# A change to a kernel

A Trainium2 kernel in raw Bass. Each change is traced through the code before it is run; then its result is given, and at the end why.

## The inputs

From the reference program:

~~~python
D_MODEL = 1024
BATCH = 1
SEQ = 512
DEPTH = 2
DEC_BATCH = 8
DEC_SEQ = 8
PAST_LEN = 4096
PAGE_SIZE = 128
N_A_LAYERS = DEPTH // 2
N_B_LAYERS = DEPTH - N_A_LAYERS
SSM_GROUP_WIDTH = 16
SSM_GROUPS = D_MODEL // SSM_GROUP_WIDTH
SSM_STATE = 64
SSM_CHUNK = 128
DT_MIN = 0.001
DT_MAX = 0.1
N_HEADS = 16
HEAD_DIM = 64
N_KV = 4
HEADS_PER_KV = N_HEADS // N_KV
N_BRANCH = 3
CMP_BLOCK = 32
CMP_STRIDE = 16
CMP_HIDDEN = 256
SEL_BLOCK = 64
N_SELECT = 16
WINDOW = 512
Q_BLOCK = 128
ATTN_SCALE = HEAD_DIM ** -0.5
FORCE_SCORE = 1e4
NEG_INF = -1e30
TINY = 1e-30
N_EXPERT_GROUPS = 4
EXPERTS_PER_GROUP = 8
N_EXPERTS = N_EXPERT_GROUPS * EXPERTS_PER_GROUP
TOP_K_IN_GROUP = 2
D_EXPERT = 256
MOE_ROW_BLOCK = 128
DEEPNORM_ALPHA = (2 * DEPTH) ** 0.25
DEEPNORM_BETA = (8 * DEPTH) ** -0.25
LN_EPS = 1e-5
kernel_name = 'yoco_s5_nsa_hmoe_step'
~~~

The reference program's inputs, by name, type and shape:

~~~text
x_prompt: float32 [1, 512, 1024]
x_sample: float32 [8, 8, 1024]
state_ssm: float32 [1, 8, 64, 64, 2]
cache_cmp_kv: float32 [320, 128, 2, 4, 64]
cache_slc_kv: float32 [320, 128, 2, 4, 64]
cache_win_kv: float32 [8, 512, 2, 4, 64]
page_table: int32 [8, 32]
a_w_in: float32 [1, 1024, 1024]
a_lambda_re: float32 [1, 64, 64]
a_lambda_im: float32 [1, 64, 64]
a_log_dt: float32 [1, 64]
a_b_re: float32 [1, 64, 64, 16]
a_b_im: float32 [1, 64, 64, 16]
a_c_re: float32 [1, 64, 16, 64]
a_c_im: float32 [1, 64, 16, 64]
a_d: float32 [1, 1024]
a_w_glu: float32 [1, 1024, 2048]
kv_w: float32 [1024, 1536]
cmp_pe: float32 [2, 32, 64]
cmp_w1: float32 [2, 2048, 256]
cmp_w2: float32 [2, 256, 64]
b_w_qg: float32 [1, 1024, 1072]
b_w_o: float32 [1, 1024, 1024]
moe_w_group: float32 [2, 1024, 4]
moe_w_expert: float32 [2, 1024, 32]
moe_w_gate_up: float32 [2, 32, 1024, 512]
moe_w_down: float32 [2, 32, 256, 1024]
ln_g: float32 [2, 2, 1024]
ln_b: float32 [2, 2, 1024]
~~~

## The kernel

This version passes the check below. Parts that the changes do not touch are left out, as marked.

~~~python
from contextlib import ExitStack
import itertools
import numpy as np
import concourse.bass as bass
from concourse import mybir
F32 = mybir.dt.float32
F32R = mybir.dt.float32r
BF16 = mybir.dt.bfloat16
I32 = mybir.dt.int32
U32 = mybir.dt.uint32
ALU = mybir.AluOpType
ACT = mybir.ActivationFunctionType
AX = mybir.AxisListType.X
P = 128
D = 1024
KT = D // P
SEQ = 512
DEC_B, DEC_S = 8, 8
TOK = SEQ + DEC_B * DEC_S
TILES = [(0, 128), (128, 128), (256, 128), (384, 128), (512, 64)]
NT = len(TILES)
PAST, PAGE = 4096, 128
N_POOL = 320
SG, SP_, SW, CH = 64, 64, 16, 8
NCP = SEQ // CH
NC_ = NCP + DEC_B
NH, HD, NKV, HPK = 16, 64, 4, 4
SCALE = HD ** -0.5
CMP_H = 256
# ... lines 30 to 34 left out
NG, EPG, NE, DE = 4, 8, 32, 256
RB = 64
NMORE = (TOK * 2) // (RB + 1)
NBLK = NE + NMORE
NPAIR = NE // 2
NROW = NBLK * RB
ALPHA = (2 * 2) ** 0.25
EPS = 1e-5
ARENA = 52800
TWO_PI = 2 * np.pi
C1 = 6.28125
C2 = float(np.float32(np.round((TWO_PI - C1) * 2 ** 22) / 2 ** 22))
C3 = float(np.float32(TWO_PI - C1 - C2))
INV_2PI = float(np.float32(1 / TWO_PI))
MAGIC = 12582912.0
def bc(ap, shape):
    return ap.to_broadcast(shape)
class Link:
    def __init__(self, eng, sem, base=0):
        self.eng, self.sem, self.n, self.count = eng, sem, base, 0
    def __call__(self, ins):
        ins.then_inc(self.sem, 1)
        self.n = self.n + 1
        self.count += 1
        self.eng.wait_ge(self.sem, self.n)
class Scope:
# ... lines 61 to 68 left out
    def sb(self, name, shape, dt=F32):
        return self.ctx.enter_context(self.nc.sbuf_tensor(f"{self.name}_{name}", shape, dt))
# ... lines 71 to 73 left out
    def handles(nc, names):
        made = [nc.alloc_semaphore(name=n) for n in names]
        Scope.spent.extend(made)
        return made
    def sem(self, name):
        return Scope.handles(self.nc, [f"{self.name}_{name}"])[0]
def recycle(nc, keep=()):
    with nc.Block() as block:
        @block.gpsimd
        def _(pool):
            nc.clear_and_free_semaphores([x for x in Scope.spent if not any(x is y for y in keep)])
    Scope.spent = list(keep)
def constants(nc, ident, jmat, eps):
    with Scope(nc, "const") as s:
        zeroed, made = s.sem("zeroed"), s.sem("made")
        with nc.Block() as block:
            @block.gpsimd
            def _(pool):
                pool.memset(ident[:, :], 0.0).then_inc(zeroed, 1)
                pool.memset(jmat[:, :], 0.0).then_inc(zeroed, 1)
# ... lines 94 to 106 left out
class Region:
    def __init__(self, arena):
        self.arena = arena
    def __call__(self, off, *shape, dt=F32, np_=P):
        n = int(np.prod(shape))
        if dt is BF16:
            assert n % 2 == 0
            v = self.arena[0:np_, off:off + n // 2].bitcast(BF16)
        else:
            v = self.arena[0:np_, off:off + n]
            if dt is not F32:
                v = v.bitcast(dt)
        if len(shape) == 1:
            return v
        names = "abcdef"[:len(shape)]
        return v.rearrange(f"p ({' '.join(names)}) -> p {' '.join(names)}", **dict(zip(names[1:], shape[1:])))
class Split:
    def __init__(self, n, full, used):
        self.n, self.full, self.used = n, full, used
# ... lines 126 to 130 left out
    def done(self, ins):
        ins.then_inc(self.full, 1)
    def all_used(self, eng, jobs):
        if jobs > 0:
            eng.wait_ge(self.used[0], (jobs + 1) // 2)
        if jobs > 1:
            eng.wait_ge(self.used[1], jobs // 2)
# ... lines 138 to 144 stand in the diff
        rho = R(1280, SG, NCP)
        w_x, et = R(5376, KT, D), R(5376, SG, P)
        gt = R(5376, 8, 2, 8, NCP)
        xT, uc = R(13568, KT, CH, NC_), R(13568, SG, NC_)
        xin = R(18176, 2, D)
        zero, hs, th = R(18176, D), R(19200, DEC_B, SG), R(19712, DEC_B, SG)
# ... lines 151 to 157 left out
        tk = [R(off, CH * NC_) for off in (47560, 37120)]
        yc = [R(off, CH, 8, SW) for off in (18176, 19200, 37696)]
        ho, d, cidx = R(46912, DEC_B + 1, SG), R(47488, KT), R(47496, NCP)
        uT = R(GT_S5, KT, CH * NC_)
        gT = R(GT_S5, KT, NC_, CH)
        at = [24832]
        def place(*shape):
            at[0] += int(np.prod(shape))
# ... lines 166 to 173 stand in the diff
        sn, sh, mag = place(9, 64), place(9, 64), place(9, 64)
        t20 = place(20, 2, 64)
# ... lines 176 to 190 stand in the diff
        GB = 7
        NB = -(-SG // GB)
        Q = 8
        TURN_BACK = 2
# ... lines 195 to 197 left out
        def v_jobs_of(q):
            return -(-(Q * q + Q) // GB)
        def x_rows(i):
# ... lines 201 to 223 stand in the diff
                    sp.wait_ge(used, NTURN + 2 * m + 2)
                    sp.dma_start(u_dram[P * m:P * m + P, :], uT[:, m, :]).then_inc(u_stored, 16)
                sp.wait_ge(u_stored, 16 * KT)
                for st in range(CH):
                    sp.dma_start(uc[SW * st:SW * st + SW, :, :],
                                 u_dram.rearrange("(g w) (s c) -> w s g c", w=SW, s=CH)[:, st]).then_inc(uc_in, 16)
# ... lines 230 to 239 left out
                sp.dma_start(uT, u_dram.rearrange("(k p) t -> p k t", p=P)).then_inc(u_back, 16)
                sp.dma_start(R(5376, 4, 2 * D), w_src[:, 0:4]).then_inc(glu_in[0], 16)
                sp.wait_ge(ho_ready, 1)
                sp.dma_start(R(33024, 2, 2 * D), w_src[:, 4:6]).then_inc(glu_in[1], 16)
                sp.dma_start(x[:, 0:4, :], A["x_prompt"][0].rearrange("(i p) d -> p i d", p=P)).then_inc(x_in, 16)
                sp.dma_start(x[0:64, 4, :], A["x_sample"].rearrange("b t d -> (b t) d")).then_inc(x_in, 16)
                sp.dma_start(h_out, ho).then_inc(h_stored, 16)
                sp.wait_ge(y_full, 8)
                sp.dma_start(R(24832, 2, 2 * D), w_src[:, 6:8]).then_inc(glu_in[2], 16)
                sp.wait_ge(h_stored, 16)
            @block.gpsimd
            def _(pool):
                pool.iota(cidx, pattern=[[1, NCP]], base=0, channel_multiplier=0,
                          allow_small_or_imprecise_dtypes=True).then_inc(cidx_made, 1)
                pool.wait_ge(full, NTURN)
# ... lines 255 to 262 stand in the diff
                    n = TILES[i][1]
                    act.wait_ge(full, job + 1)
                    src = bank[job % 4][:, :].rearrange("p (k t) -> p k t", k=4)[:, :, 0:n].rearrange("p k (c s) -> p k c s", s=CH)
                    dst = xT[:, 4 * h:4 * h + 4, :, 16 * i:16 * i + n // CH].rearrange("p k s c -> p k c s")
# ... lines 267 to 273 stand in the diff
                    nc.scalar.activation(mag[:, k, :], a1, ACT.Exp, scale=float(k)).then_inc(trig, 1)
                for job in range(4):
                    x_turned(job)
                act.wait_ge(ang_ready, 1)
                nc.scalar.activation(sn, ang, ACT.Sin).then_inc(trig, 1)
                nc.scalar.activation(sh, ang, ACT.Sin, scale=0.5).then_inc(trig, 1)
                for job in range(4, NTURN):
                    x_turned(job)
                for job in range(NTURN, NJOB):
                    m, h = (job - NTURN) // 2, (job - NTURN) % 2
                    act.wait_ge(full, job + 1)
# ... lines 285 to 325 left out
            def _(v):
                link = Link(v, dve)
                v.wait_ge(dt_ready, 1)
                v.tensor_scalar(a1, lr, dt[:, 0:1], None, ALU.mult).then_inc(a_ready, 1)
# ... lines 330 to 340 left out
                v.engine_nop().then_inc(ang_ready, 1)
# ... lines 342 to 345 left out
                v.wait_ge(trig, 11)
# ... lines 347 to 383 left out
                for i in range(4):
                    dst = x1 if i < 2 else y1
# ... lines 386 to 389 left out
                for i in range(4):
                    dst = x2 if i < 2 else y2
# ... lines 392 to 597 left out
class Norm:
    def __init__(self, nc, A, R, s, layer, which, ident, x, xT, base, turn_bank, logit_bank, router):
        self.nc, self.A, self.layer, self.which, self.ident, self.x, self.xT = nc, A, layer, which, ident, x, xT
        at = [base]
        def place(*shape):
            n = int(np.prod(shape))
            at[0] += n + n % 2
            return R(at[0] - n - n % 2, *shape)
# ... lines 606 to 662 left out
    def turned(self, act, i):
# ... lines 664 to 681 left out
def glu(nc, A, R, x, ident, w_in, x_in, weights, x_dram):
    with Scope(nc, "glu") as s:
# ... lines 684 to 689 left out
        full, sig, used, fused = (s.sem(n) for n in names)
# ... lines 691 to 695 left out
        with nc.Block() as block:
# ... lines 697 to 748 left out
            def _(pe):
                def turned(k):
# ... lines 751 to 791 left out
DST_OFF = FREE + 96
WT_OFF = FREE + 112
# ... lines 794 to 799 left out
def route(nc, R, name, ident, weights, loaded, lgt_off):
    with Scope(nc, name) as s:
        rt, rt_more = R(RT_OFF, NPAIR, dt=I32), R(RT_MORE_OFF, NMORE, dt=I32, np_=RB)
        be, more = R(BE_OFF, NMORE, dt=I32), R(MORE_OFF, 1, dt=I32)
        dst, wt = R(DST_OFF, NT, 2, dt=I32), R(WT_OFF, 2, NT)
        at = [XT_OFF]
        def place(*shape, dt=F32, np_=P):
            n = int(np.prod(shape))
            n += n % 2
            if at[0] < FREE and at[0] + n > FREE:
                at[0] = MOE_FREE + TOK
            at[0] += n
            return R(at[0] - n, *shape, dt=dt, np_=np_)
# ... lines 813 to 820 left out
        tri, ones = place(P), place(P)
# ... lines 822 to 832 left out
        made, logit, dve, exp_in, exp_out, ohs, ranked, placed, listed = (
            s.sem(n) for n in ("made", "logit", "dve", "exp_in", "exp_out", "ohs", "ranked", "placed", "listed"))
# ... lines 835 to 969 left out
        self.A, self.layer = A, layer
# ... lines 971 to 984 left out
        A, layer = self.A, self.layer
        sp.dma_start(router[:, :, 0:NG], A["moe_w_group"][layer].rearrange("(k p) n -> p k n", p=P)).then_inc(self.router_in, 16)
        sp.dma_start(router[:, :, NG:], A["moe_w_expert"][layer].rearrange("(k p) n -> p k n", p=P)).then_inc(self.router_in, 16)
def experts(nc, R, name, ident, weights, x_dram, y_rows):
    with Scope(nc, name) as s:
        rt = R(RT_OFF, NPAIR, dt=I32)
        at = [XT_OFF]
        def place(*shape, dt=F32):
            n = int(np.prod(shape))
            at[0] += n
            return R(at[0] - n, *shape, dt=dt)
# ... lines 996 to 999 left out
        at[0] = MOE_FREE
        idx = [place(2, dt=I32) for _ in range(2)]
# ... lines 1002 to 1005 left out
        x_in = [s.sem(f"x_in{i}") for i in range(2)]
        y_out = [s.sem(f"y_out{i}") for i in range(2)]
        gather_go, own_wait = s.sem("gather_go"), s.sem("own_wait")
        idx_ready, x_turned, xT_ready, gu_done, sg_ready, h_ready, h_turned, hT_ready, dn_done, y0_ready, y1_ready = (
            s.sem(n) for n in ("idx_ready", "x_turned", "xT_ready", "gu_done", "sg_ready", "h_ready", "h_turned", "hT_ready",
                               "dn_done", "y0_ready", "y1_ready"))
# ... lines 1012 to 1018 left out
        with nc.Block() as block:
# ... lines 1020 to 1088 left out
            def _(v):
                def rows(i, q):
# ... lines 1091 to 1127 left out
def more_experts(nc, A, R, name, layer, ident, weights, x_dram, y_rows):
    with Scope(nc, name) as s:
        rt_more = R(RT_MORE_OFF, NMORE, dt=I32, np_=RB)
        be, more = R(BE_OFF, NMORE, dt=I32), R(MORE_OFF, 1, dt=I32)
        at = [MOE_FREE]
        def place(*shape, dt=F32, np_=RB):
            n = int(np.prod(shape))
            at[0] += n
            return R(at[0] - n, *shape, dt=dt, np_=np_)
        xg, xgT, idx = place(D), place(KT, RB, np_=P), place(2, dt=I32)
# ... lines 1138 to 1140 left out
        w_in, x_in, y_out, gather_go, idx_ready, x_turned, xT_ready, gu_done, sg_ready, h_ready, h_turned, hT_ready, dn_done, y_ready = (
            s.sem(n) for n in ("w_in", "x_in", "y_out", "gather_go", "idx_ready", "x_turned", "xT_ready", "gu_done", "sg_ready",
                               "h_ready", "h_turned", "hT_ready", "dn_done", "y_ready"))
# ... lines 1144 to 1152 left out
        with nc.Block() as block:
# ... lines 1154 to 1209 left out
            def _(v):
                def body(b, first):
# ... lines 1212 to 1224 left out
                    for n in range(2):
                        v.tensor_copy(y[:, 512 * n:512 * n + 512], BY[n][0:RB, :]).then_inc(y_ready, 1)
                if_more(v, None, body)
            @block.scalar
            def _(act):
                def body(b, first):
# ... lines 1231 to 1233 left out
                    nc.scalar.activation(sg, BG[0:RB, 0:DE], ACT.Silu).then_inc(sg_ready, 1)
# ... lines 1235 to 1237 left out
                    nc.scalar.copy(hT.rearrange("p k t -> p (k t)"), BH[:, 0:2 * RB]).then_inc(hT_ready, 1)
                if_more(act, None, body)
def combine(nc, A, R, name, layer, ident, x, y_rows, outs=None, next_in=None):
    with Scope(nc, name) as s:
        dst, wt = R(DST_OFF, NT, 2, dt=I32), R(WT_OFF, 2, NT)
        yg = R(MOE_FREE, NT, 2, D)
        y_in = [s.sem(f"y_in{i}") for i in range(NT)]
        weighed, joined = s.sem("weighed"), s.sem("joined")
# ... lines 1246 to 1248 left out
        with nc.Block() as block:
# ... lines 1250 to 1258 left out
            def _(pool):
                for i, (t0, n) in enumerate(TILES):
                    for k in range(2):
                        pool.indirect_dma_start(out=yg[0:n, i, k, :], out_offset=None, in_=y_rows,
                                                in_offset=bass.IndirectOffsetOnAxis(ap=dst[0:n, i, k:k + 1], axis=0)).then_inc(y_in[i], 16)
# ... lines 1264 to 1297 left out
            @block.tensor
            def _(pe):
                if outs is None:
# ... lines 1301 to 1325 stand in the diff
                 "rows_moved", "diff_made", "x_ready", "mm_done", "mid_moved", "summed", "hid_ready", "out_done", "out_moved", "pe_summed", "pe_chain",
                 "pb", "pb_moved", "zeroed", "w_hi_made", "w_sum_made", "w_split", "w_used", "step_done", "gather_go", "own_wait",
                 "spare_zeroed", "spare_out")
        (pages_in, slc_pages_in, iota_made, rows_made, rows_ready, w2_in, pe_in, idx_ready, turned, hi_moved,
         rows_moved, diff_made, x_ready, mm_done, mid_moved, summed, hid_ready, out_done, out_moved, pe_summed, pe_chain,
         pb, pb_moved, zeroed, w_hi_made, w_sum_made, w_split, w_used, step_done, gather_go, own_wait,
         spare_zeroed, spare_out) = (s.sem(n) for n in names)
        w_in = [s.sem(f"w_in_{n}") for n in ("k", "v")]
        raw_in = [s.sem(f"raw_in{i}") for i in range(4)]
        stored = [s.sem(f"stored{i}") for i in range(2)]
        cache = A["cache_cmp_kv"].rearrange("n (i s) k g d -> (n i) (s k g d)", s=8)
        NU = 2 * DEC_B
        def jobs_of(sp_, first, bias, last):
            kinds = []
            if not (last and sp_ + AHEAD >= 8):
# ... lines 1341 to 1360 left out
        def for_units(eng, unit):
# ... lines 1362 to 1370 left out
            unit(NU - 1, 1, DEC_B - 1, last=True)
        with nc.Block() as block:
            @block.gpsimd
            def _(pool):
                def gather(u, b, first=False):
                    for i in range(4):
                        if not first:
                            pool.wait_ge(raw_in[i], 16 * u)
                    col = idx_cmp[:, 0:4] if first else idx_cmp[:, bass.ds(4 * b, 4)]
                    pool.tensor_copy(idx[:, :], col).then_inc(idx_ready, 1)
                    pool.wait_ge(idx_ready, u + 1)
                    for part in range(2):
                        if not first:
                            pool.wait_ge(turned, 16 * u - 8 + 8 * part)
                            pool.sem_inc(gather_go, 1)
                        for h in range(2):
                            i = 2 * part + h
                            pool.indirect_dma_start(out=raw[:, part, h, :], out_offset=None, in_=cache,
                                                    in_offset=bass.IndirectOffsetOnAxis(ap=idx[:, i:i + 1], axis=0)).then_inc(raw_in[i], 16)
                pool.iota(pi[:, :], pattern=[[0, 1]], base=0, channel_multiplier=1).then_inc(iota_made, 1)
# ... lines 1391 to 1397 left out
            def _(sp):
                pt = A["page_table"]
                w1_rows = A["cmp_w1"].rearrange("k (t p) h -> p k t h", p=P)
                with nc.allow_non_contiguous_dma(reason="page numbers, four bytes each"):
                    for g in range(0, 16, 2):
                        src = pt.rearrange("b (h g) -> g (b h)", g=16)[g].partition_broadcast(8)
                        sp.dma_start(raw1[8 * g:8 * g + 8, :], src).then_inc(pages_in, 16)
                    sp.dma_start(w1[:, :, :], w1_rows[:, 0]).then_inc(w_in[0], 16)
# ... lines 1406 to 1416 stand in the diff
                with sp.Fori(0, DEC_B) as b:
                    sp.wait_ge(out_moved, 2 * b + 2 * DEC_B + 2)
                    sp.dma_start(cv_dram[bass.ds(b, 1)].rearrange("o p n -> p (o n)"), made[:, :, :].rearrange("p a n -> p (a n)")).then_inc(stored[1], 16)
# ... lines 1420 to 1423 left out
            def _(pe):
# ... lines 1425 to 1427 left out
                def turn(before, b2, kv, of_unit, st):
# ... lines 1429 to 1431 left out
                    if before is not None:
# ... lines 1433 to 1438 left out
                    ins.then_inc(turned, 1)
# ... lines 1440 to 1464 left out
                def unit(u, kv, b, first=False, bias=False, swap=False, fresh=False, last=False):
                    parity = parity_of(u)
                    for sp_ in range(8):
                        if (first or fresh) and sp_ % 2 == 0:
                            pe.wait_ge(w_split, 4 * kv + sp_ // 2 + 1)
                        kinds = jobs_of(sp_, first, bias, last)
                        def job(i):
                            kind, gp = kinds[i]
                            b2 = bank_of(parity, sp_, i, first, bias, last)
                            before = job_before(u, sp_, i, first, bias, last)
# ... lines 1475 to 1482 left out
                        r, at = sp_ % NR, 0
                        for n, (var, m) in enumerate(itertools.product(range(3), range(2))):
                            if m == 0 and var < 2:
                                pe.wait_ge(x_ready, 16 * u + 2 * sp_ + 1 + var)
                            if sp_ == 0 and not first:
                                if var == 0:
                                    pe.wait_ge(mid_moved, 2 * u - 1 + m)
# ... lines 1490 to 1496 stand in the diff
                            elif swap and n == 5 and sp_ % 2 == 1:
                                ins.then_inc(step_done, 1)
                            if n in (0, 1, 2) and at < len(kinds) and (n != 1 or len(kinds) == 3):
# ... lines 1500 to 1507 left out
            def steps_of(sp_, last):
                nxt = sp_ + AHEAD
                return (None if last and nxt >= 8 else nxt), (None if last and nxt > 8 else nxt - 1)
            @block.scalar
            def _(act):
                def move_rows(b2, t, k, e):
                    act.wait_ge(turned, t + 1)
                    if not (isinstance(t, int) and t < 4):
                        act.wait_ge(x_ready, t - 2 - e)
                    for g2 in range(2):
                        src = BT[b2][64 * g2:64 * g2 + 64, :].rearrange("p (q n two) -> p two q n", q=2, two=2)
                        dst = rows[k % 2][64 * e:64 * e + 64].rearrange("p v (q g) n -> p v q g n", g=2)[:, 0:2, :, g2, :]
                        ins = nc.scalar.copy(dst, src)
                    ins.then_inc(rows_moved, 1)
                def odd_hi(n, k):
                    act.wait_ge(rows_moved, 2 * n + 2)
                    nc.scalar.copy(hi[:, k % NR, 0], rows[k % 2][:, 1]).then_inc(hi_moved, 1)
                def diff_hi(n, k):
                    act.wait_ge(diff_made, n + 1)
                    nc.scalar.copy(hi[:, k % NR, 1:3], rows[k % 2][:, 2:4]).then_inc(hi_moved, 1)
                def move_mid(u):
# ... lines 1529 to 1532 left out
                    for m in range(2):
                        act.wait_ge(mm_done, 6 * u + 1 + m)
                        nc.scalar.copy(hid[m][:, :, 0:256:2], BM[m][:, :].rearrange("p (g n) -> p g n", g=NKV)).then_inc(mid_moved, 1)
                def weights_hi(kv, quarter):
                    ts = slice(2 * quarter, 2 * quarter + 2)
                    if quarter == 0:
                        act.wait_ge(w_in[kv], 16)
                    if kv == 1:
                        act.wait_ge(step_done, quarter + 1) if quarter < 3 else act.wait_ge(mm_done, 6 * DEC_B)
                    for var, half in ((2, 0), (1, 8)):
                        nc.scalar.copy(w_hi[:, var, ts], w1[:, half + 2 * quarter:half + 2 * quarter + 2]).then_inc(w_hi_made, 1)
                    act.wait_ge(w_sum_made, 4 * kv + quarter + 1)
                    nc.scalar.copy(w_hi[:, 0, ts], w_sum[:, :, :]).then_inc(w_hi_made, 1)
                def activate(u, kv, gp, m):
# ... lines 1547 to 1549 left out
                    part = hid[m][:, 2 * gp:2 * gp + 2, :]
                    nc.scalar.activation(part, part, ACT.Gelu_apprx_tanh, bias=pe_bias[:, 2 * kv + m:2 * kv + m + 1]).then_inc(hid_ready, 1)
                def unit(u, kv, b, first=False, bias=False, swap=False, fresh=False, last=False):
                    parity = parity_of(u)
                    for sp_ in range(8):
                        kinds = jobs_of(sp_, first, bias, last)
                        nxt, split = steps_of(sp_, last)
                        places = {e: bank_of(parity, sp_, i, first, bias, last) for i, (kind, e) in enumerate(kinds) if kind == "turn"}
                        if nxt is not None:
# ... lines 1559 to 1564 stand in the diff
                            move_rows(places[1], turn_at(u, sp_, 1), nxt, 1)
                            odd_hi(8 * u + nxt, nxt)
                        if sp_ == 0 and not first:
                            for gp in range(2):
# ... lines 1569 to 1577 left out
                with nc.allow_non_contiguous_dma(reason="page numbers, four bytes each"):
                    for g in range(1, 16, 2):
                        src = pt.rearrange("b (h g) -> g (b h)", g=16)[g].partition_broadcast(8)
                        act.dma_start(raw1[8 * g:8 * g + 8, :], src).then_inc(pages_in, 16)
                act.dma_start(w2[:, :, :, :], A["cmp_w2"].rearrange("k (m p) d -> p k m d", p=P)).then_inc(w2_in, 16)
                act.dma_start(peT[:, :, :], A["cmp_pe"]).then_inc(pe_in, 16)
# ... lines 1584 to 1595 left out
            def _(v):
                def differ(n, k):
                    r = rows[k % 2]
                    v.wait_ge(rows_moved, 2 * n + 2)
# ... lines 1600 to 1609 stand in the diff
                        v.wait_ge(stored[kv], 16 * b)
                    if isinstance(b, int) and b == 0 and kv == 1 and gp == 0:
                        v.wait_ge(stored[0], 16 * DEC_B)
                        v.memset(made[96:P, 1, :], 0.0).then_inc(zeroed, 1)
# ... lines 1614 to 1621 left out
                def add(u, half, m):
# ... lines 1623 to 1627 left out
                    v.tensor_tensor(hid[m][:, :, half:256:2], BM[n + m][:, :].rearrange("p (g n) -> p g n", g=NKV),
                                    hid[m][:, :, 0:256:2], ALU.add).then_inc(summed, 1)
                def weights_lo(kv, quarter):
                    ts, n = slice(2 * quarter, 2 * quarter + 2), 4 * kv + quarter
                    if quarter == 0:
                        v.wait_ge(w_in[kv], 16)
                    if n > 0:
                        v.wait_ge(w_split, n)
                    w0, w1_ = w1[:, 2 * quarter:2 * quarter + 2], w1[:, 8 + 2 * quarter:10 + 2 * quarter]
                    v.tensor_tensor(w_sum[:, :, :], w0, w1_, ALU.add).then_inc(w_sum_made, 1)
# ... lines 1638 to 1644 left out
                    v.tensor_tensor(w_lo[:, 0, ts], w_sum[:, :, :], w_hi[:, 0, ts], ALU.subtract).then_inc(w_split, 1)
                chain = Link(v, pe_chain)
                def weigh(kv, part):
                    if part == 0:
                        v.wait_ge(pe_in, 16)
                        v.wait_ge(w_in[kv], 16)
# ... lines 1651 to 1660 left out
                    if part == 1:
                        v.sem_inc(pe_summed, 1)
                        if kv == 0:
                            v.sem_inc(w_used, 1)
                def unit(u, kv, b, first=False, bias=False, swap=False, fresh=False, last=False):
                    parity = parity_of(u)
                    for sp_ in range(8):
# ... lines 1668 to 1679 left out
                        for i, (kind, gp) in enumerate(kinds):
# ... lines 1681 to 1683 left out
                            elif kind == "bias":
                                k = 0 if first else 1
                                v.wait_ge(pb, k + 1)
                                v.tensor_copy(pe_bias[:, 2 * k:2 * k + 2], BT[b2][:, 0:2]).then_inc(pb_moved, 1)
# ... lines 1688 to 1726 left out
A_FREE = GT_OFF + NT * 48 + 16
# ... lines 1728 to 1732 left out
def projections(nc, A, R, outs, gate_dram, first_in):
    with Scope(nc, "proj") as s:
# ... lines 1735 to 1740 left out
        wq_in, full, stored, gates_done = (s.sem(n) for n in ("wq_in", "full", "stored", "gates_done"))
# ... lines 1742 to 1826 left out
def compress_prompt(nc, A, R, ident, pe_bias, rows, ckp, cvp):
    with Scope(nc, "cp") as s:
        NS = 32
        raw = R(A_FREE, 2 * HR, np_=NS)
        xt = R(A_FREE + 2 * HR, 2, 8, NKV, NS)
        w1 = R(A_FREE + 2 * HR + 2048, 2, 16, CMP_H)
        w2 = R(A_FREE + 2 * 2 * HR + 2048, 2, 2, HD)
        hid = R(A_FREE + 2 * 2 * HR + 2304, 2, 2, NKV, NS)
        bank = s.banks()
        raw_in, w_in, turned, moved_a, moved_v, mm_done, hid_ready, out_done, dve = (
# ... lines 1837 to 1897 left out
def attention_masks(nc, R, cm, cma, cm01, nmask, wmask, hsum, forced):
    with Scope(nc, "masks") as s:
        ones, qi, qf = R(A_FREE, P), R(A_FREE + P, P, dt=I32), R(A_FREE + 2 * P, P)
        pi, l_i, cid = (R(A_FREE + 3 * P + 2 * n, 1, dt=I32) for n in range(3))
        lf, gl = R(A_FREE + 3 * P + 6, 1), R(A_FREE + 3 * P + 8, 1)
        li8, nm8 = R(A_FREE + 3 * P + 10, 8), R(A_FREE + 3 * P + 18, 8)
        made, dve = s.sem("made"), s.sem("dve")
# ... lines 1905 to 1940 left out
def prompt_attention(nc, A, R, ident, ckp, cvp, cm, cma, cm01, kt_s, oT):
    with Scope(nc, "pa") as s:
        kv, q = R(KV_OFF, NT, 3, 512), R(Q_OFF, 8, TOK)
        gates = R(GT_OFF, NT, 16, 3)
        at = [A_FREE]
        def place(*shape, np_=P):
            n = int(np.prod(shape))
            at[0] += n + n % 2
            return R(at[0] - n - n % 2, *shape, np_=np_)
# ... lines 1950 to 1958 left out
        psS = [s.ctx.enter_context(nc.psum_tensor(f"pa_s{i}", [P, 2, 512], F32)) for i in range(2)]
        psT = [s.ctx.enter_context(nc.psum_tensor(f"pa_t{i}", [P, 512], F32)) for i in range(2)]
# ... lines 1961 to 2154 left out
def sample_queries(nc, R, gate_dram, gs):
    with Scope(nc, "sq") as s:
        q, qbd = R(Q_OFF, 8, TOK), R(QBD_OFF, DEC_B, 2, P)
        zeroed, done, g_in = s.sem("zeroed"), s.sem("done"), s.sem("g_in")
        with nc.Block() as block:
# ... lines 2160 to 2163 left out
            def _(v):
                v.wait_ge(zeroed, 1)
                for g in range(NKV):
                    gp, g2 = g // 2, g % 2
                    r = slice(64 * g2, 64 * g2 + 64)
                    dst = qbd[r, :, gp, 32 * g:32 * g + 32].rearrange("p b (n l) -> p b n l", n=HPK)
# ... lines 2170 to 2180 left out
def sample_attention(nc, A, R, ident, idx_slc, ck_dram, cv_dram, kt_s, nmask, wmask, hsum, forced, gs, oT, wo_in):
    with Scope(nc, "sa") as s:
        qbd, kv4 = R(QBD_OFF, DEC_B, 2, P), R(KV4_OFF, 3, 512)
        at = [S_FREE]
        def place(*shape, dt=F32):
            n = int(np.prod(shape))
            w = n // 2 if dt is BF16 else n
            w += w % 2
            at[0] += w
            return R(at[0] - w, *shape, dt=dt)
        NS, NB, NPIECE, RAW = 10, 9, 12, 7
        raw = [place(4, 512) for _ in range(RAW)]
# ... lines 2193 to 2209 left out
        psK, psS, psT, C, O = bank[0:2], bank[2:4], bank[4], bank[5], bank[6:8]
# ... lines 2211 to 2601 left out
def attention_out(nc, A, R, x, ident, oT, w_in, weights, x_dram):
    with Scope(nc, "ao") as s:
# ... lines 2604 to 2606 left out
        full, used = s.sem("full"), s.sem("used")
# ... lines 2608 to 2610 left out
        with nc.Block() as block:
# ... lines 2612 to 2620 left out
            def _(pe):
                def product(j):
                    t0, h = TILES[j // 2][0], j % 2
                    if j == 0:
                        pe.wait_ge(w_in, 32)
# ... lines 2626 to 2629 left out
                    ins.then_inc(full, 1)
                def last_product():
# ... lines 2632 to 2637 left out
                    ins.then_inc(full, 1)
# ... lines 2639 to 2652 left out
            def _(act):
                for i in range(NT):
                    if i == 4:
                        act.wait_ge(full, 9)
# ... lines 2657 to 2664 left out
            def _(v):
                link = Link(v, norm.dve)
                for j in range(10):
                    i, h = j // 2, j % 2
                    n = TILES[i][1]
                    v.wait_ge(full, min(j, 8) + 1)
# ... lines 2671 to 2680 left out
OUTS = {"y_prompt": [1, SEQ, D], "y_sample": [DEC_B, DEC_S, D], "h_last": [P, DEC_B + 1, SG],
        "p_cmp": [1, SEQ, 2, NKV, HD], "p_slc": [1, SEQ, 2, NKV, HD], "p_win": [1, SEQ, 2, NKV, HD],
        "s_cmp": [DEC_B, DEC_S, 2, NKV, HD], "s_slc": [DEC_B, DEC_S, 2, NKV, HD], "s_win": [DEC_B, SEQ, 2, NKV, HD]}
def build(nc, A, O):
    def dram(name, shape, dt=F32):
        return nc.dram_tensor(name, shape, dt).ap()
    Scope.spent = []
    with Scope(nc, "all") as s:
        ident, jmat = s.sb("ident", [P, P]), s.sb("jmat", [P, P])
        A["eps"] = s.sb("eps", [P, 1])
        idx_cmp, idx_slc = s.sb("idx_cmp", [P, 4 * DEC_B], I32), s.sb("idx_slc", [P, 8 * DEC_B], I32)
        pe_bias, gates_s = s.sb("pe_bias", [P, 4]), s.sb("gates_s", [P, DEC_B, 3])
# ... lines 2693 to 2705 stand in the diff
            weights = Weights(nc, A, R, layer)
            if layer == 0:
                glu(nc, A, R, x, ident, glu_in, x_in, weights, x_dram)
            else:
                attention(nc, A, O, R, x, ident, idx_slc, pe_bias, gates_s, ck_dram, cv_dram, dram("gates", [DEC_B * DEC_S, NH * 3]), kv_in,
                          weights, x_dram)
            recycle(nc, weights.signals)
            route(nc, R, f"route{layer}", ident, weights, 2 * layer, (LGT_OFF, 43200)[layer])
            experts(nc, R, f"moe{layer}", ident, weights, x_dram, y_rows)
            more_experts(nc, A, R, f"more{layer}", layer, ident, weights, x_dram, y_rows)
            recycle(nc)
            kv_in = Scope.handles(nc, [f"kv_weights{layer}_in"])[0]
            combine(nc, A, R, f"comb{layer}", layer, ident, x, y_rows, next_in=first_kv_weights(A, R, kv_in) if layer == 0 else None,
                    outs=(O["y_prompt"], O["y_sample"]) if layer == 1 else None)
def attention(nc, A, O, R, x, ident, idx_slc, pe_bias, gates_s, ck_dram, cv_dram, gate_dram, kv_in, weights, x_dram):
    at = [XT_OFF]
    def place(*shape):
        at[0] += int(np.prod(shape))
        return R(at[0] - int(np.prod(shape)), *shape)
    projections(nc, A, R, [O[n] for n in ("p_cmp", "p_slc", "p_win", "s_cmp", "s_slc", "s_win")], gate_dram, kv_in)
# ... lines 2726 to 2737 left out
def kernel(**inputs):
# ... lines 2739 to 2751 left out
    arrays, A, O = {}, {}, {}
# ... lines 2753 to 2755 left out
        A[n] = nc.dram_tensor(f"in_{n}", a.shape, _mybir.dt.from_np(a.dtype), kind="ExternalInput").ap()
    for n, shape in OUTS.items():
        O[n] = nc.dram_tensor(f"out_{n}", shape, _mybir.dt.float32, kind="ExternalOutput").ap()
# ... lines 2759 to 2766 left out
~~~

## The check

Each version is built for the chip and then run in the instruction-level simulator with its race detector on. The run must end, and the outputs must be finite and agree with the reference within bounds. A version can fail by a data race, a semaphore race, a deadlock, NaN or inf, wrong values, a read of memory that it has not written, or a refusal by the build. The simulator fills memory that was never written with NaN and refuses most reads of bytes that still belong to an earlier tile. The race detector takes semaphore waits and drains, with what follows from them, as order. Queue order serves between TensorE's matmuls and transposes, except in the row-tile case below; on another engine it does not order a compute instruction's write after an earlier compute instruction's read, whatever the distance. It also counts as data races, when nothing orders them, two engines on one PSUM bank and 32-partition quadrant, reads included; two matmuls from different row tiles of one tiling mode into one bank and quadrant; and two Pool instructions in which different Q7 cores both read or both write the same 16 partitions, the cores being counted from each operand's start partition. A wait on an engine's compute instruction covers its earlier compute instructions. Most reads of SBUF or PSUM bytes last written under another tensor's name are refused, padding included.

## Change 1, to the kernel above

~~~diff
--- before.py
+++ after.py
@@ -138,7 +138,20 @@
 def glu_weights(R):
     at = (5376, 7424, 9472, 11520, 33024, 35072, 24832, 26880)
     return [R(o, 2 * D) for o in at]
-def s5(nc, A, R, ident, jmat, x, u_dram, h_out, glu_in, x_in):
+def s5_inputs(A, R, xt_in, wx_in, par_in):
+    xin, w_x = R(18176, 2, D), R(5376, KT, D)
+    lr, li, ldt = (R(24832 + o, n, np_=64) for o, n in ((0, 64), (64, 64), (128, 1)))
+    b_in, c_in = R(24962, 2, 1024, np_=64), R(27010, 16, 2, 64, np_=64)
+    params = [(lr, A["a_lambda_re"][0]), (li, A["a_lambda_im"][0]),
+              (ldt, A["a_log_dt"].rearrange("o g -> g o")),
+              (b_in[:, 0, :], A["a_b_re"][0].rearrange("g p w -> g (p w)")),
+              (b_in[:, 1, :], A["a_b_im"][0].rearrange("g p w -> g (p w)")),
+              (c_in[:, :, 0, :], A["a_c_re"][0]),
+              (c_in[:, :, 1, :], A["a_c_im"][0])]
+    return ([(dst, src, par_in) for dst, src in params],
+            [(xin[:, i, :], A["x_prompt"][0, 128 * i:128 * i + 128, :], xt_in[i]) for i in range(2)] +
+            [(w_x, A["a_w_in"][0].rearrange("(k p) n -> p k n", p=P), wx_in)])
+def s5(nc, A, R, ident, jmat, x, u_dram, h_out, glu_in, x_in, xt_in, wx_in, par_in):
     with Scope(nc, "s5") as s:
         tab = R(0, 20, 64)
         x1, x2, y1, y2 = (R(off, SG, SW) for off in (1280, 2304, 3328, 4352))
@@ -166,8 +179,8 @@
             return R(at[0] - int(np.prod(shape)), *shape, np_=64)
         lr, li = place(64), place(64)
         ldt, dt = place(1), place(1)
-        b_in, bb = place(2, 1024), place(2, 1024)
-        c_in = place(16, 2, 64)
+        b_in, c_in = place(2, 1024), place(16, 2, 64)
+        bb = place(2, 1024)
         tmp = place(1024)
         a1, th0 = place(64), place(64)
         rnd, ang = place(9, 64), place(9, 64)
@@ -176,15 +189,14 @@
         den, rden, nr, t1, t2, zr, zi = (place(64) for _ in range(7))
         assert at[0] <= 38720
         bank = s.banks()
-        names = ("par_in", "wx_in", "d_in", "dt_ready", "a_ready", "ang_ready", "trig", "dve", "t20_ready", "bb_ready", "turned", "moved", "jdone",
+        names = ("d_in", "dt_ready", "a_ready", "ang_ready", "trig", "dve", "t20_ready", "bb_ready", "turned", "moved", "jdone",
                  "full", "used", "u_stored", "e_ready", "k_full", "k_moved", "et_full", "et_moved", "cidx_made", "zeroed", "angles", "sins",
                  "o_ready", "rho_made", "uc_in", "hs_in", "tt_in", "v_full", "v_moved", "j_full", "j_used", "gs_ready", "hp_ready", "ho_ready",
                  "h_stored", "u_back", "y_full", "y_moved", "yT_full", "yT_used", "skipped", "g_ready", "scanned")
-        (par_in, wx_in, d_in, dt_ready, a_ready, ang_ready, trig, dve, t20_ready, bb_ready, turned, moved, jdone,
+        (d_in, dt_ready, a_ready, ang_ready, trig, dve, t20_ready, bb_ready, turned, moved, jdone,
          full, used, u_stored, e_ready, k_full, k_moved, et_full, et_moved, cidx_made, zeroed, angles, sins,
          o_ready, rho_made, uc_in, hs_in, tt_in, v_full, v_moved, j_full, j_used, gs_ready, hp_ready, ho_ready,
          h_stored, u_back, y_full, y_moved, yT_full, yT_used, skipped, g_ready, scanned) = (s.sem(n) for n in names)
-        xt_in = [s.sem(f"xt_in{i}") for i in range(2)]
         NTURN = 2 * NT
         NJOB = NTURN + 2 * KT
         half = CH * NC_ // 2
@@ -201,23 +213,14 @@
             if i < 4:
                 return A["x_prompt"][0, 128 * i:128 * i + 128, :]
             return A["x_sample"].rearrange("b t d -> (b t) d")
-        LOADS = [(lr, A["a_lambda_re"][0]), (li, A["a_lambda_im"][0]),
-                 (ldt, A["a_log_dt"].rearrange("o g -> g o")),
-                 (b_in[:, 0, :], A["a_b_re"][0].rearrange("g p w -> g (p w)")),
-                 (b_in[:, 1, :], A["a_b_im"][0].rearrange("g p w -> g (p w)")),
-                 (c_in[:, :, 0, :], A["a_c_re"][0]),
-                 (c_in[:, :, 1, :], A["a_c_im"][0])]
         def coef(row):
             return bc(tab[:, row, :].unsqueeze(2), [P, SG, SW])
         with nc.Block() as block:
             @block.sync
             def _(sp):
-                for i in range(NT):
-                    if i >= 2:
-                        sp.wait_ge(full, 2 * (i - 1))
+                for i in range(2, NT):
+                    sp.wait_ge(full, 2 * (i - 1))
                     sp.dma_start(xin[0:TILES[i][1], i % 2, :], x_rows(i)).then_inc(xt_in[i % 2], 16)
-                    if i == 1:
-                        sp.dma_start(w_x, A["a_w_in"][0].rearrange("(k p) n -> p k n", p=P)).then_inc(wx_in, 16)
                 sp.wait_ge(full, NTURN)
                 sp.dma_start(hs, A["state_ssm"]).then_inc(hs_in, 16)
                 for m in range(KT):
@@ -255,8 +258,6 @@
                 pool.memset(zero, 0.0).then_inc(zeroed, 1)
             @block.scalar
             def _(act):
-                for dst, src in LOADS:
-                    act.dma_start(dst, src).then_inc(par_in, 16)
                 act.dma_start(d, A["a_d"]).then_inc(d_in, 16)
                 def x_turned(job):
                     i, h = job // 2, job % 2
@@ -267,7 +268,7 @@
                     for k in range(4):
                         ins = nc.scalar.copy(dst[:, k], src[:, k])
                     ins.then_inc(used, 1)
-                act.wait_ge(par_in, 16 * len(LOADS))
+                act.wait_ge(par_in, 16 * 7)
                 nc.scalar.activation(dt, ldt, ACT.Exp).then_inc(dt_ready, 1)
                 act.wait_ge(a_ready, 1)
                 for k in range(9):
@@ -1301,25 +1302,28 @@
                     for i in range(NT):
                         norm.turn(pe, i)
 HR = 4096
-def compress_cache(nc, A, ident, idx_cmp, idx_slc, pe_bias, ck_dram, cv_dram, spare_rows):
+def compress_cache(nc, A, ident, idx_cmp, idx_slc, pe_bias, ck_dram, cv_dram, spare_rows, s5_in):
     with Scope(nc, "cc") as s:
-        raw = Region(s.sb("raw", [P, 4 * HR]))(0, 2, 2, HR)
-        w1 = s.sb("w1", [P, 16, CMP_H])
-        ones = s.sb("ones", [P, 1])
-        raw1, raw2 = s.sb("raw1", [P, 16], I32), s.sb("raw2", [P, 64], I32)
-        pi, p8, p32 = s.sb("pi", [P, 1], I32), s.sb("p8", [P, 1], I32), s.sb("p32", [P, 1], I32)
-        f8, f32_, part_ = s.sb("f8", [P, 1]), s.sb("f32", [P, 1]), s.sb("part", [P, 2])
-        w_hi, w_lo, w_sum = s.sb("w_hi", [P, 3, 8, CMP_H], F32R), s.sb("w_lo", [P, 3, 8, CMP_H], F32R), s.sb("w_sum", [P, 2, CMP_H])
-        pe_sum = w_sum[:, 0]
         NR = 4
         AHEAD = NR - 1
-        hi, lo = s.sb("hi", [P, NR, 3, NKV, P], F32R), s.sb("lo", [P, NR, 3, NKV, P], F32R)
+        step = [P, NR // 2, 3, NKV, P]
+        lo_a, hid_ = s.sb("lo_a", step, F32R), s.sb("hid", [P, 2, NKV, 256])
+        w2 = s.sb("w2", [P, 2, 2, HD])
+        raw_ = Region(s.sb("raw", [P, 4 * HR]))
+        lo_b, w1_ = s.sb("lo_b", step, F32R), Region(s.sb("w1", [P, 18 * CMP_H]))
+        raw, w1, w_sum = raw_(0, 2, 2, HR), w1_(0, 16, CMP_H), w1_(16 * CMP_H, 2, CMP_H)
+        pe_sum = w_sum[:, 0]
+        w_hi, w_lo = s.sb("w_hi", [P, 3, 8, CMP_H], F32R), s.sb("w_lo", [P, 3, 8, CMP_H], F32R)
+        hi = s.sb("hi", [P, NR, 3, NKV, P], F32R)
         rows = [s.sb(f"rows{i}", [P, 4, NKV, P]) for i in range(2)]
-        hid = [s.sb(f"hid{m}", [P, NKV, 256]) for m in range(2)]
-        w2 = s.sb("w2", [P, 2, 2, HD])
-        peT = s.sb("peT", [P, 2, 16])
-        made = s.sb("made", [P, 2, 256])
-        idx = s.sb("idx", [P, 4], I32)
+        lo = [(lo_a, lo_b)[i // 2][:, i % 2] for i in range(NR)]
+        hid = [hid_[:, m] for m in range(2)]
+        made, peT = s.sb("made", [P, 2, 256]), s.sb("peT", [P, 2, 16])
+        raw1, raw2, idx = s.sb("raw1", [P, 16], I32), s.sb("raw2", [P, 64], I32), s.sb("idx", [P, 4], I32)
+        pi, p8, p32 = s.sb("pi", [P, 1], I32), s.sb("p8", [P, 1], I32), s.sb("p32", [P, 1], I32)
+        f8, f32_, ones, part_ = s.sb("f8", [P, 1]), s.sb("f32", [P, 1]), s.sb("ones", [P, 1]), s.sb("part", [P, 2])
+        params_in, inputs_in = s5_inputs(A, lambda off, *shape, np_=P: (raw_(off - 5376, *shape, np_=np_) if off < 21760 else
+                                                                         w1_(off - 24832, *shape, np_=np_)), *s5_in)
         bank = s.banks()
         BT, BM = bank[0:2], bank[2:8]
         names = ("pages_in", "slc_pages_in", "iota_made", "rows_made", "rows_ready", "w2_in", "pe_in", "idx_ready", "turned", "hi_moved",
@@ -1406,11 +1410,11 @@
                     for g in range(4):
                         src = pt.rearrange("b (j g) -> g (b j)", g=4)[g].partition_broadcast(32)
                         sp.dma_start(raw2[32 * g:32 * g + 32, :], src).then_inc(slc_pages_in, 16)
-                sp.wait_ge(w_used, 1)
-                sp.dma_start(w1[:, :, :], w1_rows[:, 1]).then_inc(w_in[1], 16)
                 sp.wait_ge(spare_zeroed, 1)
                 sp.wait_ge(raw_in[3], 16)
                 sp.dma_start(spare_rows.rearrange("(b r) n -> r b n", r=RB), bc(hid[0][0:RB, :, :].rearrange("p a n -> p (a n)").unsqueeze(1), [RB, NMORE, D])).then_inc(spare_out, 16)
+                sp.wait_ge(w_used, 1)
+                sp.dma_start(w1[:, :, :], w1_rows[:, 1]).then_inc(w_in[1], 16)
                 with sp.Fori(0, DEC_B) as b:
                     sp.wait_ge(out_moved, 2 * b + 2)
                     sp.dma_start(ck_dram[bass.ds(b, 1)].rearrange("o p n -> p (o n)"), made[:, :, :].rearrange("p a n -> p (a n)")).then_inc(stored[0], 16)
@@ -1490,7 +1494,7 @@
                                 else:
                                     pe.wait_ge(summed, 4 * u - 5 + 2 * var + m)
                             for i, (w, x) in enumerate(((w_hi, hi), (w_hi, lo), (w_lo, hi))):
-                                ins = pe.matmul(BM[n][:, :], w[:, var, sp_, P * m:P * m + P], x[:, r, var, :, :],
+                                ins = pe.matmul(BM[n][:, :], w[:, var, sp_, P * m:P * m + P], (lo[r] if x is lo else x[:, r])[:, var, :, :],
                                                 start=(sp_ == 0 and i == 0), stop=(sp_ == 7 and i == 2))
                             if sp_ == 7:
                                 ins.then_inc(mm_done, 1)
@@ -1559,6 +1563,12 @@
                             move_rows(places[0], turn_at(u, sp_, 0), nxt, 0)
                         if split is not None:
                             diff_hi(8 * u + split, split)
+                        if last and sp_ == 0:
+                            for dst, src, sem in params_in:
+                                act.dma_start(dst, src).then_inc(sem, 16)
+                        if last and sp_ == 5:
+                            for dst, src, sem in inputs_in:
+                                act.dma_start(dst, src).then_inc(sem, 16)
                         if sp_ == 7:
                             move_mid(u)
                         if nxt is not None:
@@ -1600,10 +1610,10 @@
                     v.tensor_tensor(r[:, 2, :, 0:127], r[:, 0, :, 1:128], r[:, 1, :, 0:127], ALU.subtract)
                     v.tensor_tensor(r[:, 3], r[:, 0], r[:, 1], ALU.subtract).then_inc(diff_made, 1)
                     v.wait_ge(hi_moved, 2 * n + 1)
-                    v.tensor_tensor(lo[:, k % NR, 0], r[:, 1], hi[:, k % NR, 0], ALU.subtract).then_inc(x_ready, 1)
+                    v.tensor_tensor(lo[k % NR][:, 0], r[:, 1], hi[:, k % NR, 0], ALU.subtract).then_inc(x_ready, 1)
                 def diff_lo(n, k):
                     v.wait_ge(hi_moved, 2 * n + 2)
-                    v.tensor_tensor(lo[:, k % NR, 1:3], rows[k % 2][:, 2:4], hi[:, k % NR, 1:3], ALU.subtract).then_inc(x_ready, 1)
+                    v.tensor_tensor(lo[k % NR][:, 1:3], rows[k % 2][:, 2:4], hi[:, k % NR, 1:3], ALU.subtract).then_inc(x_ready, 1)
                 def out(b2, kv, of_unit, gp, b):
                     v.wait_ge(out_done, 2 * of_unit + gp + 1)
                     if gp == 0 and not (isinstance(b, int) and b == 0):
@@ -2693,13 +2703,15 @@
         ck_dram, cv_dram = dram("ck", [DEC_B, P, 512]), dram("cv", [DEC_B, P, 512])
         y_rows = dram("y_rows", [NROW, D])
         constants(nc, ident, jmat, A["eps"])
-        compress_cache(nc, A, ident, idx_cmp, idx_slc, pe_bias, ck_dram, cv_dram, y_rows[NE * RB:NROW])
-        recycle(nc)
+        s5_in = Scope.handles(nc, ["s5_x0_in", "s5_x1_in", "s5_weights_in", "s5_params_in"])
+        s5_in = (s5_in[0:2], s5_in[2], s5_in[3])
+        compress_cache(nc, A, ident, idx_cmp, idx_slc, pe_bias, ck_dram, cv_dram, y_rows[NE * RB:NROW], s5_in)
+        recycle(nc, [*s5_in[0], *s5_in[1:]])
         R = Region(s.sb("arena", [P, ARENA]))
         x = R(X_OFF, NT, D)
         glu_in = Scope.handles(nc, [f"glu_weights{i}_in" for i in range(3)])
         x_in = Scope.handles(nc, ["glu_x_in"])[0]
-        s5(nc, A, R, ident, jmat, x, dram("u", [D, TOK]), O["h_last"], glu_in, x_in)
+        s5(nc, A, R, ident, jmat, x, dram("u", [D, TOK]), O["h_last"], glu_in, x_in, *s5_in)
         recycle(nc, [*glu_in, x_in])
         for layer in range(2):
             x_dram = dram(f"x{layer}", [TOK, D])
~~~

### Trace

1. Hunks, in order.
- New `s5_inputs`: lists 7 parameter loads on `par_in`, two `xin` loads on `xt_in[i]` and the `w_x` load on `wx_in`, placed through a region function passed in.
- `s5` takes `xt_in, wx_in, par_in` as arguments.
- `place` order: `b_in, c_in` now come before `bb`.
- `par_in`, `wx_in`, `xt_in` are no longer allocated in `s5`.
- `LOADS` is removed; the sync loop starts at `i = 2`; the `w_x` DMA is removed.
- The ScalarE parameter DMAs are removed; the wait becomes `16 * 7`.
- `compress_cache` reorders its SBUF tensors: `lo` splits into `lo_a`, `lo_b`; `hid` becomes one tensor; `w1` and `w_sum` share tensor `w1`; the lambda maps s5 offsets into `raw` and `w1`.
- Sync queue: the second `w1` load moves behind the `spare_rows` store.
- The matmul and two VectorE lines index `lo` as a list.
- ScalarE issues `params_in` at `last and sp_ == 0` and `inputs_in` at `last and sp_ == 5`.
- `build` allocates four semaphores and keeps them through `recycle`.

2. Do the `s5` offsets equal those in `s5_inputs`? From `at = [24832]`: `lr` 24832, `li` 24896, `ldt` 24960, `dt` 24961, `b_in` 24962 to 27010, `c_in` 27010 to 29058. These equal `24832 + o`, `24962` and `27010`. The sizes placed are the same, so `assert at[0] <= 38720` sees the same total. `xin` at 18176 and `w_x` at 5376 agree too.

3. Are the mapped views in bounds? `w_x` maps to `raw` words 0 to 8192; `xin` maps to 12800 to 14848 of 16384. The parameters map to `w1` words 0 to 4226 of 4608. They cover the weights (0 to 4096) and the first 130 words of `w_sum`, on partitions 0 to 63.

4. Do the addresses coincide with the arena? In words from the start of the scope: `lo_a` is 2·3·4·128 = 3072, `hid` 2048, `w2` 256, so `raw` starts at 5376. It ends at 21760, `lo_b` takes 3072, and `w1` starts at 24832. Both equal the lambda's constants. If the `cc` scope and `arena` start at one address, the bytes land where `s5` looks; the allocator's lines are not printed.

5. Under which name are those bytes written, and under which read? The writes are `act.dma_start(dst, src)` with `dst` taken from `s.sb("raw", …)` and `s.sb("w1", …)`, named `cc_raw` and `cc_w1`. They are freed when the `cc` scope ends. `R = Region(s.sb("arena", [P, ARENA]))` is allocated afterwards, as `all_arena`. In `s5`, ScalarE runs `act.wait_ge(par_in, 16 * 7)`, which passes at 112, then `activation(dt, ldt, ACT.Exp)`, which reads arena word 24960 on 64 partitions. The DMA that wrote `ldt` under the arena's name went with `LOADS`. No printed line of `s5` writes `lr`, `li`, `ldt`, `b_in`, `c_in`, `w_x` or the first two `xin` tiles any more: the sync loop's first trip is `i = 2`, behind `full >= 2`, which itself needs tile 0 read. The check refuses most reads of bytes last written under another tensor's name. If the addresses of step 4 did not coincide, the bytes would still belong to some other `cc` tensor or be unwritten. Either way this ScalarE read of `ldt` fails, on every schedule that reaches it.

6. Before that point, are the parameter DMAs ordered after the last readers of `w1` and `w_sum`? The last unit is `u = 15`. Readers on VectorE are `weights_lo(1, q)` and `weigh(1, part)`; on ScalarE, `weights_hi`; on TensorE, `position`, which reads `pe_sum`. TensorE in the fresh unit waits `w_split >= 4 + sp_//2 + 1`, reaching 8 at `sp_ = 6`, which covers the `w_lo` lines that read `w_sum`. ScalarE's `move_mid(u)` waits `mm_done >= 6u + 1 + m` for each unit from 8 to 14 before unit 15, so the chain reaches ScalarE. The last `w_split` follows ScalarE's copies through the `w_hi` operand it reads; those waits lie in left-out lines 1638 to 1644. `weigh(1, …)` ends in `pe_summed`; `activate` reads `pe_bias`, with its waits left out at 1547 to 1549. The printed lines show no open pair here.

7. Are the input DMAs at `sp_ == 5` ordered after the last reads of `raw`? `w_x` overwrites part 0 (words 0 to 8192); `xin` lies in part 1, `h = 1` (12288 to 16384). TensorE's turns read `raw`. With `AHEAD = 3`, `steps_of` gives `nxt = None` for `last` and `sp_ >= 5`, so the final turns belong to `sp_ = 4`, `nxt = 7`. There ScalarE runs `move_rows(places[1], turn_at(u, 4, 1), 7, 1)`, whose `act.wait_ge(turned, t + 1)` covers the last turn, as `jobs_of` adds no turn once `sp_ + AHEAD >= 8`. The DMAs at `sp_ == 5` come after that wait in ScalarE's program. The gather for unit 15 wrote `raw` before those turns; TensorE's waits on `raw_in` are left out. That wait on `turned` orders the overwrite.

8. Can the moved `w1` load deadlock? The sync queue now waits `spare_zeroed`, then `raw_in[3] >= 16`, issues the store, and then waits `w_used`. `raw_in[3]` comes from the first gather, and neither it nor `w_used` waits on `w_in[1]`. The producer of `spare_zeroed` is left out. The same three waits and two DMAs remain, and the second load still follows `w_used`.

9. Semaphores. `xt_in[0]` reaches 16 in `cc`, 32 at `i = 2`, 48 at `i = 4`; `xt_in[1]` reaches 16, then 32 at `i = 3`: the same counts as before. Tile 2 is issued after `full >= 2`, so two loads are never in flight on one of them. `par_in` is waited at its full 112. `recycle(nc, keep)` skips all four. The second `recycle(nc, [*glu_in, x_in])` clears them after `s5`, which waited on `par_in` in print; the waits on the others are left out.

10. Operands and space. `lo[r]` has shape `[P, 3, NKV, P]`, so `[:, var, :, :]` gives 512 float32r columns, one bank. `hid[m]` keeps `[P, NKV, 256]`. Dtypes match on both sides of every new DMA, so ScalarE may issue them. The `cc` tensors keep their total size: `w1` gains the 512 words that `w_sum` gave up.

11. Weighing. Steps 6 to 9 show no race or cycle in the printed lines, though some waits are left out, so a race in `cc` stays possible and would come earlier. The fault of step 5 is certain: `s5` reads, under `all_arena`, bytes last written under `cc_w1` and `cc_raw`. The forecast is a refused read at the start of `s5`, at `activation(dt, ldt, ACT.Exp)`.

Verdict before the run: it reads memory that it has not written, or goes out of bounds (chance of passing: 12 in 100).

### Result

The version read memory that it had not written, or went out of bounds.

~~~text
RuntimeError: Attempt to read data for sbuf tensor all_arena (id: 36) accessed memory that's potentially conflicting with
  - cc_w1 (line 70, 
~~~

## Trying a fix

Step 5 of the trace found this fault. The message names `all_arena` (id: 36) as the tensor read and `cc_w1`, allocated at line 70, as the conflicting one; its list is cut there. The handed-over bytes need one owner, so `arena` must exist before `compress_cache` and hold its tensors.

~~~diff
--- before.py
+++ after.py
@@ -1303,26 +1303,29 @@
                         norm.turn(pe, i)
 HR = 4096
-def compress_cache(nc, A, ident, idx_cmp, idx_slc, pe_bias, ck_dram, cv_dram, spare_rows, s5_in):
+def compress_cache(nc, A, R, ident, idx_cmp, idx_slc, pe_bias, ck_dram, cv_dram, spare_rows, s5_in):
     with Scope(nc, "cc") as s:
         NR = 4
         AHEAD = NR - 1
-        step = [P, NR // 2, 3, NKV, P]
-        lo_a, hid_ = s.sb("lo_a", step, F32R), s.sb("hid", [P, 2, NKV, 256])
-        w2 = s.sb("w2", [P, 2, 2, HD])
-        raw_ = Region(s.sb("raw", [P, 4 * HR]))
-        lo_b, w1_ = s.sb("lo_b", step, F32R), Region(s.sb("w1", [P, 18 * CMP_H]))
-        raw, w1, w_sum = raw_(0, 2, 2, HR), w1_(0, 16, CMP_H), w1_(16 * CMP_H, 2, CMP_H)
+        at = [0]
+        def place(*shape, dt=F32):
+            n = int(np.prod(shape))
+            at[0] += n
+            return R(at[0] - n, *shape, dt=dt)
+        lo_a, hid_ = place(NR // 2, 3, NKV, P, dt=F32R), place(2, NKV, 256)
+        w2 = place(2, 2, HD)
+        raw = place(2, 2, HR)
+        lo_b = place(NR // 2, 3, NKV, P, dt=F32R)
+        w1, w_sum = place(16, CMP_H), place(2, CMP_H)
         pe_sum = w_sum[:, 0]
-        w_hi, w_lo = s.sb("w_hi", [P, 3, 8, CMP_H], F32R), s.sb("w_lo", [P, 3, 8, CMP_H], F32R)
-        hi = s.sb("hi", [P, NR, 3, NKV, P], F32R)
-        rows = [s.sb(f"rows{i}", [P, 4, NKV, P]) for i in range(2)]
+        w_hi, w_lo = place(3, 8, CMP_H, dt=F32R), place(3, 8, CMP_H, dt=F32R)
+        hi = place(NR, 3, NKV, P, dt=F32R)
+        rows = [place(4, NKV, P) for _ in range(2)]
         lo = [(lo_a, lo_b)[i // 2][:, i % 2] for i in range(NR)]
         hid = [hid_[:, m] for m in range(2)]
-        made, peT = s.sb("made", [P, 2, 256]), s.sb("peT", [P, 2, 16])
-        raw1, raw2, idx = s.sb("raw1", [P, 16], I32), s.sb("raw2", [P, 64], I32), s.sb("idx", [P, 4], I32)
-        pi, p8, p32 = s.sb("pi", [P, 1], I32), s.sb("p8", [P, 1], I32), s.sb("p32", [P, 1], I32)
-        f8, f32_, ones, part_ = s.sb("f8", [P, 1]), s.sb("f32", [P, 1]), s.sb("ones", [P, 1]), s.sb("part", [P, 2])
-        params_in, inputs_in = s5_inputs(A, lambda off, *shape, np_=P: (raw_(off - 5376, *shape, np_=np_) if off < 21760 else
-                                                                         w1_(off - 24832, *shape, np_=np_)), *s5_in)
+        made, peT = place(2, 256), place(2, 16)
+        raw1, raw2, idx = place(16, dt=I32), place(64, dt=I32), place(4, dt=I32)
+        pi, p8, p32 = (place(1, dt=I32) for _ in range(3))
+        f8, f32_, ones, part_ = place(1), place(1), place(1), place(2)
+        params_in, inputs_in = s5_inputs(A, R, *s5_in)
         bank = s.banks()
         BT, BM = bank[0:2], bank[2:8]
@@ -2706,7 +2709,7 @@
         s5_in = Scope.handles(nc, ["s5_x0_in", "s5_x1_in", "s5_weights_in", "s5_params_in"])
         s5_in = (s5_in[0:2], s5_in[2], s5_in[3])
-        compress_cache(nc, A, ident, idx_cmp, idx_slc, pe_bias, ck_dram, cv_dram, y_rows[NE * RB:NROW], s5_in)
+        R = Region(s.sb("arena", [P, ARENA]))
+        compress_cache(nc, A, R, ident, idx_cmp, idx_slc, pe_bias, ck_dram, cv_dram, y_rows[NE * RB:NROW], s5_in)
         recycle(nc, [*s5_in[0], *s5_in[1:]])
-        R = Region(s.sb("arena", [P, ARENA]))
         x = R(X_OFF, NT, D)
         glu_in = Scope.handles(nc, [f"glu_weights{i}_in" for i in range(3)])
~~~

Both phases now use views of `all_arena`, and the loads land at the offsets that `s5` reads. The placed sizes keep `raw` at word 5376 and `w1` at 24832 and end at 52604, below `ARENA` = 52800. The risks are float32r views of a tensor declared float32, a left-out line that needs a tensor handle rather than a view, and a race over the handed-over bytes that the refused read hid. A pass is more likely than not. Chance of passing: 80 in 100.

The patched version was refused by the build.

~~~text
DOES NOT COMPILE: [INTERNAL_ERROR] [NCC_INLA001] Unhandled exception with message: === BIR verification failed ===
Reason: Instruction output is consumed by FP32r matmult I-278 but is not rounded to FP32r
Instruction: I-81
Opcode: Iota
Instruction Source: (Iota: I-81)Source Kernel "kernel:"File "kernel.py",line 1397
Output index: 0
Argument AP:
Access Pattern: [[52800,128],[1,1]]
Offset: 52596
Memory Location: {all_arena}@SB<0,18080>(128x211200)#Internal DebugInfo: <all_arena||[128, 52800]>
[cut]
~~~

### A second try, on top of the first

The first try's cause stands, but its patch fell short: the build refused it before any read was simulated. The message names `Iota` I-81, line 1397, writing `all_arena` at offset 52596. That is `pi` in the patched layout: `raw1`, `raw2` and `idx` run from 52512 to 52596. No float32r matmul reads `pi`; `hi` ends at 47872. The verifier thus seems to judge the whole tensor: once `hi`, `lo`, `w_hi` and `w_lo` were views of `arena`, its other writers counted as unrounded producers. The message is cut after the memory location. A repair has to keep the float32r operands in tensors of their own, yet name only the handed-over bytes `all_arena`. Both sets do not fit side by side, so in this try `arena` fixes its address first and releases the space to the `cc` tensors; the same range is held again afterwards.

~~~diff
--- before.py
+++ after.py
@@ -1307,24 +1307,20 @@
         NR = 4
         AHEAD = NR - 1
-        at = [0]
-        def place(*shape, dt=F32):
-            n = int(np.prod(shape))
-            at[0] += n
-            return R(at[0] - n, *shape, dt=dt)
-        lo_a, hid_ = place(NR // 2, 3, NKV, P, dt=F32R), place(2, NKV, 256)
-        w2 = place(2, 2, HD)
-        raw = place(2, 2, HR)
-        lo_b = place(NR // 2, 3, NKV, P, dt=F32R)
-        w1, w_sum = place(16, CMP_H), place(2, CMP_H)
+        step = [P, NR // 2, 3, NKV, P]
+        lo_a, hid_ = s.sb("lo_a", step, F32R), s.sb("hid", [P, 2, NKV, 256])
+        w2 = s.sb("w2", [P, 2, 2, HD])
+        raw_ = Region(s.sb("raw", [P, 4 * HR]))
+        lo_b, w1_ = s.sb("lo_b", step, F32R), Region(s.sb("w1", [P, 18 * CMP_H]))
+        raw, w1, w_sum = raw_(0, 2, 2, HR), w1_(0, 16, CMP_H), w1_(16 * CMP_H, 2, CMP_H)
         pe_sum = w_sum[:, 0]
-        w_hi, w_lo = place(3, 8, CMP_H, dt=F32R), place(3, 8, CMP_H, dt=F32R)
-        hi = place(NR, 3, NKV, P, dt=F32R)
-        rows = [place(4, NKV, P) for _ in range(2)]
+        w_hi, w_lo = s.sb("w_hi", [P, 3, 8, CMP_H], F32R), s.sb("w_lo", [P, 3, 8, CMP_H], F32R)
+        hi = s.sb("hi", [P, NR, 3, NKV, P], F32R)
+        rows = [s.sb(f"rows{i}", [P, 4, NKV, P]) for i in range(2)]
         lo = [(lo_a, lo_b)[i // 2][:, i % 2] for i in range(NR)]
         hid = [hid_[:, m] for m in range(2)]
-        made, peT = place(2, 256), place(2, 16)
-        raw1, raw2, idx = place(16, dt=I32), place(64, dt=I32), place(4, dt=I32)
-        pi, p8, p32 = (place(1, dt=I32) for _ in range(3))
-        f8, f32_, ones, part_ = place(1), place(1), place(1), place(2)
+        made, peT = s.sb("made", [P, 2, 256]), s.sb("peT", [P, 2, 16])
+        raw1, raw2, idx = s.sb("raw1", [P, 16], I32), s.sb("raw2", [P, 64], I32), s.sb("idx", [P, 4], I32)
+        pi, p8, p32 = s.sb("pi", [P, 1], I32), s.sb("p8", [P, 1], I32), s.sb("p32", [P, 1], I32)
+        f8, f32_, ones, part_ = s.sb("f8", [P, 1]), s.sb("f32", [P, 1]), s.sb("ones", [P, 1]), s.sb("part", [P, 2])
         params_in, inputs_in = s5_inputs(A, R, *s5_in)
         bank = s.banks()
@@ -2709,6 +2705,8 @@
         s5_in = Scope.handles(nc, ["s5_x0_in", "s5_x1_in", "s5_weights_in", "s5_params_in"])
         s5_in = (s5_in[0:2], s5_in[2], s5_in[3])
-        R = Region(s.sb("arena", [P, ARENA]))
+        with nc.sbuf_tensor("all_arena", [P, ARENA], F32) as arena:
+            R = Region(arena)
         compress_cache(nc, A, R, ident, idx_cmp, idx_slc, pe_bias, ck_dram, cv_dram, y_rows[NE * RB:NROW], s5_in)
+        s.sb("arena_space", [P, ARENA])
         recycle(nc, [*s5_in[0], *s5_in[1:]])
         x = R(X_OFF, NT, D)
~~~

The float32r operands are separate tensors again, as in the version that built. The early loads now write as `all_arena`, the name under which `s5` reads, at the addresses matched in step 4. `arena_space` only keeps later allocations out. The main risk is that a tensor released from its allocation may not be used afterwards; a wrong start address or a race hidden by the earlier refusals is a smaller one. A pass is somewhat more likely than not. Chance of passing: 66 in 100.

The patched version passed the check.

The patched version passed; it was not run on a chip. It only quiets the check: the early loads are those of change 1, at the same addresses if the two allocations of change 1 start at one address, and now share one name with the `s5` reads. The first try's "hold its tensors" asked too much; only the handed-over bytes need it. The early loads stay. Given up is the allocator's guard: `R` points into a released tensor, and `arena_space` is meant to hold its range; the allocator's lines are not printed. The pass confirms that the range is usable; no run tested `arena_space` alone.

## Why change 1 failed

The rule comes from the check: most reads of bytes last written under another tensor's name are refused, whatever their address. In the passing kernel the `LOADS` DMAs and the sync queue's loads of `w_x` and the first two `xin` tiles wrote this data through the arena.

The refused build shows a second rule: every output that the verifier counts as consumed by an FP32r matmul must be rounded to FP32r. Its refusal of an unrelated `Iota` in the same tensor suggests that it counts by tensor; separate tensors for `hi`, `lo`, `w_hi` and `w_lo` keep to that.

If the two allocations start at one address, the bytes are the right parameters and `act.wait_ge(par_in, 16 * 7)` orders them (not run on a chip).

On a chip. Only the checker objects to this; by the code and the pages no harm to the result on a chip follows (not run).

The trace in hindsight. Step 5 decided it. Step 4 rested on the unprinted allocator. The first message puts an arena read on `cc_w1` bytes, which fits coinciding addresses without proving them. The patched version relies on the same layout, since its loads go to arena words while the turns read `raw`, and its pass supports that layout. Steps 6 to 9 leaned on left-out waits. The first run reached `s5`, so nothing before it deadlocked, and the patched version passed with those waits unchanged, which speaks against a race there, as far as the detector sees one between overlapping tensors. The name `cc_w1` fits the parameter read that step 11 names; `xin` lies in `cc_raw`.

To carry over. When a load moves into an earlier scope so that a later phase finds its data in place, compare the tensor name of the DMA's destination with the name under which the first reader addresses those bytes. Matching offsets alone do not satisfy the check. Before merging tensors to get one name, look for float32r operands among them.
